# A change to a kernel

A Trainium2 kernel in Tile. Each change is traced through the code before it is run; then its result is given, and at the end why.

## The inputs

From the reference program:

~~~python
D_MODEL = 1024
BATCH = 1
SEQ = 1024
DEPTH = 1
CHUNK = 64
Q_BLOCK = 128
HEAD_DIM = 64
FOX_HEADS = 8
DSA_HEADS = 8
IDX_HEADS = 8
IDX_DIM = 32
TOPK_MAX = 256
ROPE_THETA = 500000.0
ROPE_FRACTION = 4
D_FF = 2816
N_SUBLAYERS = 3
NORM_EPS = 1e-6
FOX_WIDTH = FOX_HEADS * HEAD_DIM
DSA_WIDTH = DSA_HEADS * HEAD_DIM
IN_SIZES = (FOX_WIDTH, FOX_WIDTH, FOX_WIDTH, FOX_HEADS, DSA_WIDTH, HEAD_DIM, HEAD_DIM, IDX_HEADS * IDX_DIM, IDX_DIM, IDX_HEADS, D_MODEL, D_MODEL)
D_IN = sum(IN_SIZES)
kernel_name = 'hybrid_fox_dsa_macaron_block'
_drawn_inputs = setup_inputs
def setup_inputs(seed: int = 0) -> dict:
    key = jax.random.key(seed)
    ks = jax.random.split(key, 24)
    L = DEPTH
    def nrm(k, shape, fan_in, gain=1.0):
        return jax.random.normal(k, shape, jnp.float32) * (gain * fan_in ** -0.5)
    x = jax.random.normal(ks[0], (BATCH, SEQ, D_MODEL), jnp.float32)
    c = jax.random.normal(ks[1], (BATCH, D_MODEL), jnp.float32)
    offsets = jax.random.randint(ks[2], (BATCH, 1), 0, 1024) * CHUNK
    positions = (offsets + jnp.arange(SEQ, dtype=jnp.int32)[None, :]).astype(jnp.int32)
    ada_w = nrm(ks[3], (L, D_MODEL, 3 * N_SUBLAYERS * D_MODEL), D_MODEL, 0.5)
    ada_b = 0.02 * jax.random.normal(ks[4], (L, 3 * N_SUBLAYERS * D_MODEL), jnp.float32)
    norm_g = 1.0 + 0.05 * jax.random.normal(ks[5], (L, N_SUBLAYERS, D_MODEL), jnp.float32)
    ffn1_w1 = nrm(ks[6], (L, D_MODEL, D_FF), D_MODEL)
    ffn1_w3 = nrm(ks[7], (L, D_MODEL, D_FF), D_MODEL)
    ffn1_w2 = nrm(ks[8], (L, D_FF, D_MODEL), D_FF)
    w_in = nrm(ks[9], (L, D_MODEL, D_IN), D_MODEL)
    fox_f_bias = 2.0 + 0.1 * jax.random.normal(ks[10], (L, FOX_HEADS), jnp.float32)
    fox_qk_g = 1.0 + 0.05 * jax.random.normal(ks[11], (L, 2, HEAD_DIM), jnp.float32)
    dsa_qk_g = 1.0 + 0.05 * jax.random.normal(ks[12], (L, 2, HEAD_DIM), jnp.float32)
    w_br_fox = nrm(ks[13], (L, FOX_WIDTH, D_MODEL), FOX_WIDTH)
    w_br_dsa = nrm(ks[14], (L, DSA_WIDTH, D_MODEL), DSA_WIDTH)
    w_out = nrm(ks[15], (L, D_MODEL, D_MODEL), D_MODEL)
    ffn2_w1 = nrm(ks[16], (L, D_MODEL, D_FF), D_MODEL)
    ffn2_w3 = nrm(ks[17], (L, D_MODEL, D_FF), D_MODEL)
    ffn2_w2 = nrm(ks[18], (L, D_FF, D_MODEL), D_FF)
    return {'x': x, 'c': c, 'positions': positions, 'ada_w': ada_w, 'ada_b': ada_b,
            'norm_g': norm_g, 'ffn1_w1': ffn1_w1, 'ffn1_w3': ffn1_w3, 'ffn1_w2': ffn1_w2,
            'w_in': w_in, 'fox_f_bias': fox_f_bias, 'fox_qk_g': fox_qk_g, 'dsa_qk_g': dsa_qk_g,
            'w_br_fox': w_br_fox, 'w_br_dsa': w_br_dsa, 'w_out': w_out,
            'ffn2_w1': ffn2_w1, 'ffn2_w3': ffn2_w3, 'ffn2_w2': ffn2_w2}
def setup_inputs(seed=0):
    import zlib
    import numpy as np
    out = dict(_drawn_inputs(seed))
    spreads = {}
    factors = {'ada_b': 3.705, 'norm_g': 4.454, 'fox_f_bias': 64.0, 'fox_qk_g': 8.0, 'dsa_qk_g': 8.0}
    for name, (base, spread) in spreads.items():
        noise = np.random.default_rng([zlib.crc32(name.encode()), seed]).standard_normal(out[name].shape)
        drawn = base * np.exp(spread * noise) if base else spread * noise
        out[name] = jnp.asarray(drawn.astype(out[name].dtype))
    for name, factor in factors.items():
        out[name] = (out[name] * factor).astype(out[name].dtype)
    return out
~~~

## The kernel

This version passes the check below. Parts that the changes do not touch are left out, as marked.

~~~python
from bisect import insort
from contextlib import ExitStack
from copy import copy
from itertools import islice
from random import Random
import re
import numpy as np
import concourse.bass as bass
import concourse.tile as tile
from concourse import mybir
F32 = mybir.dt.float32
F32R = mybir.dt.float32r
BF16 = mybir.dt.bfloat16
F16 = mybir.dt.float16
# ... lines 15 to 20 left out
PSUM = bass.MemoryType.PSUM
DRAM = bass.MemoryType.DRAM
D = 1024
T = 1024
FF = 2816
NF = FF // 128
H = 512
# ... lines 28 to 35 left out
WIDTH = {BF16: 2, U16: 2, F16: 2}
def rearranged(shape, pattern, **sizes):
    left, right = ([g.strip("()").split() for g in re.findall(r"\([^)]*\)|\S+", side)] for side in pattern.split("->"))
    sizes = dict(sizes)
# ... lines 40 to 45 left out
class View:
# ... lines 47 to 55 left out
    def shape(self):
        shape, dt = list(self.tile.full), self.tile.dt
        for name, a, kw in self.ops:
# ... lines 59 to 69 left out
            elif name == "to_broadcast":
                shape = list(a[0])
            elif name == "rearrange":
                shape = rearranged(shape, *a, **kw)
            elif name == "bitcast":
                shape = shape[:-1] + [shape[-1] * WIDTH.get(dt, 4) // WIDTH.get(a[0], 4)]
                dt = a[0]
        return shape
    def region(self):
# ... lines 79 to 82 left out
        for j, n in zip(i if isinstance(i, tuple) else (i,), self.tile.full):
# ... lines 84 to 86 left out
            elif isinstance(j, int):
# ... lines 88 to 93 left out
        for name, a, kw in self.ops:
            t = t[a[0]] if name == "__getitem__" else getattr(t, name)(*a, **kw)
        return t
class LateTile(View):
    def __init__(self, pool, shape, dt, kw):
        self.tile, self.ops = self, ()
        self.pool, self.full, self.dt, self.kw, self.t = pool, list(shape), dt, kw, None
        self.key = (id(pool), kw.get("tag") or id(self))
        self.uses, self.log, self.slot, self.first = 0, [], None, None
    def real(self):
        if self.t is None:
            kw = self.kw
            if self.pool.own and kw.get("tag"):
                if self.slot is None:
                    free = self.pool.plan.slots(self)
                    free.sort()
                    self.slot = free.pop(0)[1]
                    free.append(((free[-1][0] if free else 0.0) + 1.0, self.slot))
                kw = dict(kw, tag=f"{kw['tag']}{self.slot}", bufs=1)
            self.t = self.pool.p.tile(self.full, self.dt, **kw)
        return self.t
class LatePool:
    def __init__(self, plan, p, space, own):
        self.plan, self.p, self.space, self.own = plan, p, space, own
    def reserve(self, shape, dt, tag, n):
        for i in range(n):
            self.p.tile(list(shape), dt, tag=f"{tag}{i}", name=tag, bufs=1)
    def tile(self, shape, dt, **kw):
        t = LateTile(self, shape, dt, kw)
        if not self.plan.on:
            t.real()
        return t
class Task:
    def __init__(self, i, engine, op, a, kw):
        self.i, self.engine, self.op, self.a, self.kw = i, engine, op, a, kw
        self.after, self.left, self.ready, self.new, self.placed = [], 0, 0.0, [], False
# ... lines 130 to 137 left out
class Plan:
    ENGINES = ("tensor", "vector", "scalar", "gpsimd", "sync")
    def __init__(self, tc):
        self.tc, self.on, self.tasks, self.behind, self.inorder = tc, False, [], 0, False
# ... lines 142 to 151 left out
    def together(self, took, *calls):
        if not self.on:
            for c in calls:
                self.issue("tensor", *c)
            return
        self.take("tensor", "together", calls[0][1], {}, calls, took)
    def take(self, engine, op, a, kw, calls=None, took=0.0):
# ... lines 159 to 161 left out
        t.rank, t.fixed = t.i + self.behind, self.inorder and engine == "sync"
        t.calls, t.took = calls or ((op, a, kw),), took
        self.tasks.append(t)
        writes, reads = [], []
        for _, b, w in t.calls:
            writes += [v for v in (b[0], w.get("accum_out")) if isinstance(v, View)]
            reads += [v for v in list(b[1:]) + [x for n, x in w.items() if n != "accum_out"] if isinstance(v, View)]
        before = set()
        for views, write in ((reads, False), (writes, True)):
            for v in views:
                r = v.region()
                for r2, j, w2 in v.tile.log:
                    if (write or w2) and j != t.i and all(p < q2 and p2 < q for (p, q), (p2, q2) in zip(r, r2)):
# ... lines 175 to 180 left out
        t.ready = max([getattr(v.tile, "written", 0.0) for v in reads] + [0.0])
        tiles = {id(v.tile): v.tile for v in reads + writes + self.wanted}
        self.wanted = []
        for x in tiles.values():
            if x.t is None and x.first is None:
                t.new.append(x)
                x.first = t.i
            elif x.t is None:
                before.add(x.first)
            x.uses += 1
        t.stored = op == "dma_start" and isinstance(a[0], View) and a[0].tile.pool.space == DRAM
        t.tiles = list(tiles.values())
        t.written = [v.tile for v in writes]
# ... lines 194 to 199 left out
        t.n, t.rows = int(np.prod(shape[1:])), shape[0]
# ... lines 201 to 209 left out
        elif engine == "vector":
            if op in ("tensor_scalar", "tensor_copy", "reciprocal"):
# ... lines 212 to 216 left out
        if engine == "tensor" and not took:
            m = a[2] if op == "matmul" else a[1]
            w = a[1].shape
            t.cols = int(np.prod(w[1:])) if a[1].tile.dt not in (BF16, F16) else 64
            t.exact = m.tile.dt in (F32R, BF16, F16) or any(o[0] == "bitcast" and F32R in o[1] for o in m.ops)
# ... lines 222 to 226 left out
    def close(self):
        self.on = False
        for x in self.kept.values():
            if x.slot is not None:
                self.slots(x).append((x.end, x.slot))
        self.kept = {}
    def slots(self, x):
        return self.done.setdefault(x.key, [(0.0, i) for i in range(x.kw.get("bufs", 1))])
    def length(self, t, e):
# ... lines 236 to 240 left out
        if e == "tensor":
            if t.took:
                return t.took, 0.23
            if t.exact:
                d = max(0.04, 0.003 + n / 2286.0)
                if t.cols == 128 and n < 256 and t.rows > 1:
                    d = 0.11
            elif t.op == "transpose":
                d = n / 1174.0
            else:
                d = max(0.224, 0.009 + n / (595.0 if t.rows > 1 else 1200.0))
            return d, 0.23
        more = "accum_out" in t.kw
        if e == "scalar":
            ap = sum(isinstance(t.kw.get(x), View) for x in ("bias", "scale"))
            start = 0.07 if isinstance(t.a[1], View) and t.a[1].tile.pool.space == PSUM else 0.11
            return start + n / 1200.0 + (0.14 if more else 0.0) + (0.06 if ap else 0.0), 0.16
        if e == "gpsimd":
            if t.op in ("tensor_scalar", "memset"):
                return 0.24 + n / 1190.0, 0.105
            return 0.06 + n / 440.0, 0.105
        if t.op == "tensor_tensor_scan":
            d = 0.15 + n / 480.0
        elif t.op == "tensor_tensor_reduce":
# ... lines 265 to 270 stand in the diff
            d = 0.07 + n / 960.0
        return max(0.2, d), 0.145
    def deadlines(self, slack):
        tasks = self.tasks
        at = 0.0
        ordered = sorted(tasks, key=lambda t: t.rank)
        for t in ordered:
# ... lines 278 to 280 left out
            t.due = at + slack
            if t.engine == "tensor":
                t.due = at
                at += t.len
# ... lines 285 to 291 left out
        for n, t in enumerate(ordered):
# ... lines 293 to 295 left out
        for t in ordered:
            for x in t.new:
                if not x.kw.get("tag"):
                    continue
                q = frees.setdefault(x.key, [])
                n = count.get(x.key, 0)
                if n < x.kw["bufs"]:
                    count[x.key] = n + 1
                elif q:
# ... lines 305 to 307 left out
            for i in ends.get(t.pos, ()):
                if i in born and id(born[i]) not in self.kept and born[i].kw.get("tag"):
                    frees.setdefault(born[i].key, []).append(i)
        for t in reversed(ordered):
# ... lines 312 to 314 left out
            for u in soft.get(t.pos, ()):
                d = min(d, u.due - t.len - t.lat)
            t.due = t.i - 1e5 if t.fixed else d
    def place(self, tie, noise, strict, spare, wide):
# ... lines 319 to 321 left out
        free, port, wire = dict(self.free), dict(self.port), self.wire
        done = {s: sorted(v) for s, v in self.done.items()}
        tiles = {id(x): x for t in tasks for x in t.tiles}
        uses, ends, writ, slots = ({i: f(x) for i, x in tiles.items()} for f in (
            lambda x: x.uses, lambda x: getattr(x, "end", 0.0), lambda x: getattr(x, "written", 0.0), lambda x: x.slot))
        waiting = {e: [] for e in self.ENGINES}
# ... lines 328 to 336 left out
        todo = sorted(range(len(tasks)), key=lambda i: tasks[i].rank)
        at, window = 0, self.window * wide // 200
        def room(t):
            when = 0.0
            if t.rank > low + window:
                return None
            for s, n, bufs in t.need:
                first = news[s][0] == t.i
                if not first and bufs <= max(strict, 1):
                    return None
                got = done[s]
                if len(got) < n + (0 if first else min(spare, bufs // 4)):
# ... lines 349 to 352 left out
        while len(order) < len(tasks):
            best = None
            while placed[todo[at]]:
                at += 1
            low = tasks[todo[at]].rank
# ... lines 358 to 398 left out
            for x in t.written:
# ... lines 400 to 417 left out
    def flush(self, keep=()):
# ... lines 419 to 422 left out
        for t in tasks:
            t.tagged = [x for x in t.new if x.kw.get("tag")]
# ... lines 425 to 439 left out
        end, order, self.free, self.port, self.wire, self.done, uses, ends, writ, slots = best
        for x in {id(x): x for t in tasks for x in t.tiles}.values():
            n = id(x)
            x.uses, x.end, x.written, x.slot = uses[n], ends[n], writ[n], slots[n]
# ... lines 444 to 446 left out
        with self.tc.manual_schedule():
            for s, _, t, e, _ in self.trace:
                for c in t.calls:
# ... lines 450 to 477 left out
def rsqrt(k, y, v, pool, tag, bufs=2):
# ... lines 479 to 482 left out
    for _ in range(3):
# ... lines 484 to 516 left out
def norm_apply(k, s, hf, x, rb, cs=range(8)):
# ... lines 518 to 552 left out
        self.parts = [room([128, D], f"d_{name}{x}") for x in "hl"]
# ... lines 554 to 638 left out
    hf, o = tk // 4, (tk % 4) * 128
# ... lines 640 to 652 left out
def rope_tables(k, pos_i, room, inv_t):
# ... lines 654 to 656 left out
    ang, kk, low, a2 = (room[:, i * n:i * n + n].rearrange("p (a b) -> p a b", a=8) for i in range(4))
# ... lines 658 to 687 left out
def rope(k, x, nh, cs, half, tmp, eng, tks=slice(0, 8)):
# ... lines 689 to 720 left out
def small_parts(k, p, tmp, ps_t):
# ... lines 722 to 753 left out
    for hf in range(2):
        pt = ps_t(F32)
# ... lines 756 to 762 left out
def index_scores(k, p, tmp, ps_t, ps2):
# ... lines 764 to 775 left out
    for hf in range(2):
        pt = ps_t(F32R)
        for b in range(4):
            nc.tensor.transpose(pt[:, b * 128:b * 128 + 128], iks[:, hf * 4 + b, :], k.ident_r)
        nc.vector.tensor_copy(ikt[:, hf * H:hf * H + H], pt.bitcast(F32))
    for h0 in (0, 2, 4, 6):
# ... lines 782 to 787 left out
        for h in range(h0, h0 + 2):
            iqt = p.tile([128, 768], F32R, tag="iqt", name="iqt", bufs=2)
            for c0, n in ((0, 4), (4, 2)):
                pt = ps_t(F32R)
                for b in range(n):
                    nc.tensor.transpose(pt[:, b * 128:b * 128 + 128], iqs[:, c0 + b, h - h0, :], k.ident_r)
                nc.scalar.activation(iqt[:, c0 * 128:(c0 + n) * 128], pt[:, :n * 128].bitcast(F32), AF.Copy)
            for qb in range(2, 8):
# ... lines 796 to 801 left out
                r = tmp.tile([128, T], F32, tag="ir", name="ir", bufs=2)
# ... lines 803 to 812 left out
def topk(k, tmp):
# ... lines 814 to 841 left out
    def halves(qb):
# ... lines 843 to 846 left out
        a = tmp.tile([128, T], U16, tag="tka", name="tka", bufs=1)[:, :n]
# ... lines 848 to 850 left out
    def signs(x, c):
        for qb in (7, 6, 5):
            j = tmp.tile([128, T], BF16, tag="tka", name="tks", bufs=1)[:, :(qb + 1) * 128]
# ... lines 854 to 863 left out
    def both():
# ... lines 865 to 871 left out
        for qb in (7, 6, 5):
            e = tmp.tile([128, T], U16, tag="tke", name="tke", bufs=1)[:, :(qb + 1) * 128]
# ... lines 874 to 887 left out
    for i, _ in enumerate(rounds()):
# ... lines 889 to 891 left out
    for _ in b:
        yield
def masks(k, tmp):
    nc = k.nc
    for qb in range(2, 8):
        w = (qb + 1) * 128
        t, s = k.thr[:, qb - 2:qb - 1], k.s[qb]
        e, y = (tmp.tile([128, T], BF16, tag="tk" + x, name="tk" + x, bufs=1)[:, :w] for x in "ey")
        g = tmp.tile([128, T], F32, tag="tkg", name="tkg", bufs=1)[:, :w]
        need = tmp.tile([128, 2], F32, tag="tkn", name="tkn", bufs=2)
        nc.vector.tensor_scalar(e, s, t, None, op0=ALU.is_gt, op1=ALU.add, accum_out=need[:, 0:1])
        nc.vector.tensor_scalar(need[:, 1:2], need[:, 0:1], -1.0, float(TOPK), op0=ALU.mult, op1=ALU.add)
        nc.vector.tensor_scalar(e, s, t, None, op0=ALU.is_equal)
        yield
        nc.vector.tensor_scalar(y, s, t, BIG, op0=ALU.is_lt, op1=ALU.mult)
        nc.vector.tensor_tensor_scan(g, e, e, 0.0, op0=ALU.add, op1=ALU.bypass)
        yield
        nc.vector.scalar_tensor_tensor(e, g, need[:, 1:2], e, op0=ALU.is_gt, op1=ALU.mult)
        k.mask[qb] = s.bitcast(BF16)[:, :w]
        nc.vector.scalar_tensor_tensor(k.mask[qb], e, BIG, y, op0=ALU.mult, op1=ALU.add)
        yield
# ... lines 913 to 938 left out
def natural_group(k, p, tmp, src, ptile, wide, normed=True, weight=2.5):
# ... lines 940 to 959 left out
def fox_group(k, p, tmp, src, i, ptile, wide=False):
# ... lines 961 to 983 left out
class Ahead:
    def __init__(self, k, parts, n):
        self.k, self.parts, self.q, self.n = k, list(parts), [], n
        self.fill(n)
    def fill(self, n):
        while self.parts and len(self.q) < n:
            src, cols, ring = self.parts.pop(0)
# ... lines 991 to 995 left out
def gates(k, ws, hf, tmp, ptile, fine=1, n=16):
    nc = k.nc
    for b in range(n):
        w = next(ws)
        tick(k)
        ps = ptile()
        for i, c in enumerate(proj_t(k, ps, w, hf)):
# ... lines 1003 to 1009 stand in the diff
        yield
    while k.tails:
        tick(k)
def last_gate(k, part, ptile):
    nc = k.nc
    w = {}
    for j in range(2):
        for n, d in enumerate(part.parts):
# ... lines 1018 to 1023 left out
    t = t512(k, name="gt")
    nc.scalar.activation(t, ps, AF.Tanh, scale=0.5)
    k.st.dma_start(k.d_gate[15, :, H:2 * H], t)
def value_scales(k, pt):
    nc = k.nc
    m, ps = k.vmax, pt(F32)
# ... lines 1030 to 1037 left out
    nc.vector.reciprocal(k.vs, ps[:, 256:258])
    nc.vector.tensor_scalar(k.vs, k.vs, 2.0 ** 14, None, op0=ALU.mult)
def v_stack(k, p, src, i):
# ... lines 1041 to 1043 left out
    for h in range(src.shape[2] // 64):
        x = src[:, :, h * 64:h * 64 + 64]
        v = p.tile([128, 8, 128], F16, tag="vst", name="vst", bufs=4)
# ... lines 1047 to 1050 left out
def turned(k, out, src, n, gain, ps_t):
    nc = k.nc
    nc.want(*out)
    rows = slice(0, n)
    for hf in range(2):
        pt = ps_t(F32)
        for b in range(4):
            nc.tensor.transpose(pt[rows, b * 128:b * 128 + 128], src(hf * 4 + b), k.ident)
        sl = slice(hf * H, hf * H + H)
        hi, lo = (t[rows, sl] for t in out)
        if gain is None:
            nc.scalar.activation(hi, pt[rows, :], AF.Copy)
            nc.vector.tensor_sub(lo, pt[rows, :], hi.bitcast(F32))
        else:
            nc.scalar.activation(hi, pt[rows, :], AF.Copy, scale=gain)
            nc.vector.scalar_tensor_tensor(lo, pt[rows, :], gain, hi.bitcast(F32), op0=ALU.mult, op1=ALU.subtract)
        if n == 64:
            for t in out:
                nc.gpsimd.tensor_scalar(t[64:128, sl], t[rows, sl].bitcast(F32), 1.0, 1.0, op0=ALU.mult, op1=ALU.mult)
        yield
def q_parts(k, src, gain, ps_t):
# ... lines 1072 to 1078 stand in the diff
def att_scores(k, p, heads, j, ps2):
# ... lines 1080 to 1086 stand in the diff
            n, m = chunks((qb + 1) * 128)
            if n == 1:
                t = ps2()
                ps[qb] = [t[:, 0:512], t[:, 512:1024]]
            else:
                ps[qb] = [ps2() for _ in heads]
            cs = slice(qb * 128, qb * 128 + 128)
            for i in range(n):
                for x, (qi, ki) in enumerate(((0, 0), (0, 1), (1, 0))):
                    for h, hd in enumerate(heads):
                        r = slice(h * 64, h * 64 + 64)
                        last = x == 2 and not (hd.diag and i == n - 1)
                        calls.append(("matmul", (ps[qb][h][:, i * 512:i * 512 + m], hd.q[qi][r, cs], hd.kk[ki][r, i * m:i * m + m]),
                                      dict(start=x == 0, stop=last)))
                    took += 0.004 + m / 2286.0
        for qb in qbs:
            n, m = chunks((qb + 1) * 128)
            e = (n - 1) * 512 + m
            for h, hd in enumerate(heads):
                if hd.diag:
                    calls.append(("matmul", (ps[qb][h][:, e - 128:e], k.ident_b, k.causal_b), dict(start=False, stop=True)))
                    took += 0.065
        nc.together(took, *calls)
        mn, c0, rows = p.tile([128, 8], F32, tag="mn", name="mn", bufs=4), 2 * len(qbs), {}
        for a, qb in enumerate(qbs):
# ... lines 1112 to 1127 stand in the diff
                t, r = rows[c], mn[:, c0 + c:c0 + c + 1]
                hi, lo = pp[:, o:o + w], pp[:, o + w:o + 2 * w]
# ... lines 1130 to 1159 stand in the diff
    c = int(not hds[0].diag)
    t = p.tile([64, H], F32, tag="yt", name="yt", bufs=2)
    nc.scalar.activation(t, py[64:128, :], AF.Copy, scale=k.vu[64:128, c:c + 1])
    nc.vector.scalar_tensor_tensor(t, py[0:64, :], k.vu[0:64, c:c + 1], t, op0=ALU.mult, op1=ALU.add)
    hds[0].st.dma_start(hds[0].y[:, j * 256:j * 256 + 256].rearrange("(h p) c -> p h c", h=2),
                        t.rearrange("p (h c) -> p h c", h=2))
    yield
# ... lines 1167 to 1170 left out
def fox_q(k, pr, ps_t):
    a, k.nat_k = (nat(k, k.d_qkv[i][:, :, pr * 128:pr * 128 + 128]) for i in range(2))
    yield
    yield from q_parts(k, lambda i: a[:, i, :], k.g_fq, ps_t)
def pair_heads(k, p, kind, pr, ps_t, out):
    nc = k.nc
    if kind == "fox":
        if pr > 0:
            yield from fox_q(k, pr, ps_t)
        b = k.nat_k
        yield from k_parts(k, p, lambda i: b[:, i, :], 128, k.g_fk, ps_t)
        t = nat(k, k.d_qkv[2][:, :, pr * 128:pr * 128 + 128])
        v = v_stack(k, p, t, 0)
    else:
        t = nat(k, k.d_dq[:, :, pr * 128:pr * 128 + 128])
        yield
        yield from q_parts(k, lambda i: t[:, i, :], None, ps_t)
    heads = []
    for h in range(2):
        hd = Head()
        hd.q = k.qs
        hd.y = out[pr]
        hd.st = nc.gpsimd if kind == "dsa" and pr == 3 else nc.sync
# ... lines 1194 to 1200 stand in the diff
        else:
            hd.kk = k.dks
            hd.addend = lambda qb: k.mask[qb]
            hd.v = lambda b, n: k.dvs[:, b, 0:n]
        heads.append(hd)
    yield
    k.ready = heads
def attention(k, p, kind, npairs, out, ps2, ps_t, ps_y):
    pend = ()
    yield from pair_heads(k, p, kind, 0, ps_t, out)
    for pr in range(npairs):
        heads = k.ready
        prep = pair_heads(k, p, kind, pr + 1, ps_t, out) if pr + 1 < npairs else iter(())
        order = (3, 2, 1, 0) if kind == "dsa" and pr == npairs - 1 else (0, 1, 2, 3)
        for j in order:
            yield from att_scores(k, p, heads, j, ps2)
            if pend:
                yield from att_values(k, p, *pend, ps_y)
            next(prep, None)
            next(prep, None)
            pend = ([copy(hd) for hd in heads], j)
        for _ in prep:
            pass
    yield from att_values(k, p, *pend, ps_y)
# ... lines 1225 to 1259 left out
        for _ in range(10):
# ... lines 1261 to 1273 left out
class ModQuarter:
# ... lines 1275 to 1277 left out
    def load(self, g):
        k, n = self.k, self.N
        t = t512(k, name="mraw")
        c0 = self.i * D + self.q * n
        k.nc.sync.dma_start(t.rearrange("p (a n) -> p a n", a=2),
                            k.ada_w[g * 256:g * 256 + 256, c0:c0 + n].rearrange("(a p) n -> p a n", p=128))
        self.raws += [t[:, 0:n], t[:, n:2 * n]]
    def add(self):
        k, nc = self.k, self.k.nc
        acc = t512(k, name="macc")[:, 0:self.N]
        for kc, t in enumerate(self.raws):
# ... lines 1289 to 1294 left out
    def row(self):
        k, nc = self.k, self.k.nc
        t = self.bank()[0:1, 0:self.N]
        for kc, r in enumerate(self.raws):
# ... lines 1299 to 1308 left out
    gens, on, n = list(gens), [], 0
# ... lines 1310 to 1317 left out
def mod_done(k, i, t, b0, n):
    nc = k.nc
    m = k.mod[:, i * 8 + b0:i * 8 + b0 + n]
    nc.vector.tensor_add(m, t[:, 0:n], k.ada_b[:, i * 8 + b0:i * 8 + b0 + n])
    s, j = i // 3, i % 3
    c8 = slice(s * 8 + b0, s * 8 + b0 + n)
    if j == 1:
        nc.vector.scalar_tensor_tensor(k.A[:, c8], m, 1.0, k.ng[:, c8], op0=ALU.add, op1=ALU.mult)
    elif j == 2:
        nc.vector.tensor_scalar(k.G[:, c8], m, 0.5, None, op0=ALU.mult)
PAIRS = NF // 2
class Operands:
# ... lines 1330 to 1351 left out
    def first(self):
        for c0 in (0, 4):
            for c in range(4):
                self.block(c0 + c)
            yield
    def second(self):
# ... lines 1358 to 1397 left out
class UpPair:
    def __init__(self, k, i, w13, wq, bank, d_g, any_):
# ... lines 1400 to 1402 left out
        self.ahead, self.early, self.first = [], 0, False
# ... lines 1404 to 1426 left out
        on = ps is not None
# ... lines 1428 to 1432 left out
    def tile(self):
        return t512(self.k, name="z")
# ... lines 1435 to 1543 left out
class Down:
    ORDER = (("a11", "b11", None), ("a12", "b21", "s3"), ("s2", "t2", "s2"), ("a11", "t3", "s1"), ("a22", "t4", "s4"),
             ("a21", "t1", None), ("a12", "b22", None))
    BANKS, APART = "xxyxxyy", {0: 2, 3: 2, 5: 2, 6: 3}
# ... lines 1548 to 1615 left out
    def run(self, steps={}):
        k = self.k
        for p, (first, _, early) in enumerate(self.ORDER):
# ... lines 1619 to 1628 left out
            def mms(d, q):
                w, m = ops[q]
                c = slice(d * 128, d * 128 + 128)
                mm3(k, ps[d], w[0][:, c], w[1][:, c], *m, new and q == 0, q == PAIRS - 1, skip_group_check=True)
            together = PAIRS - self.APART.get(p, 0)
            for q in range(PAIRS):
                for f in steps.get((p, q), ()):
# ... lines 1636 to 1641 left out
                w = self.wq.split(self.a[first][q])
# ... lines 1643 to 1645 left out
                if q < together:
                    for d in range(4):
                        mms(d, q)
            for d in range(4):
                for q in range(together, PAIRS):
# ... lines 1651 to 1659 left out
def half_weight(k, src, j, home):
    return split_halves(k, src.parts, j) if isinstance(src, Pre) else k.wq.split(k.wq.raw(src, j, home))
class Merged:
# ... lines 1663 to 1684 left out
    def late(self, name):
        for t in self.raw.get(name, ()):
            self.pair(name, t)
def branches(k, wbr, pt1, steps):
    nc = k.nc
    y = [[], []]
    def load_y(br):
        for hf in range(2):
            for pr in range(4):
                t = k.h_tile(hf, F32)
                nc.sync.dma_start(t, k.d_y[br][pr][:, hf * H:hf * H + H])
# ... lines 1696 to 1699 left out
    for c in range(4):
# ... lines 1701 to 1703 left out
        for key in sorted(keys, key=lambda x: x[2] if c else x[0]):
# ... lines 1705 to 1712 left out
            for kb in range(4):
                mm3(k, q, *part4([w[br][i]], kb), *y[hf][br * 4 + kb], kb == 0, kb == 3)
            nc.vector.scalar_tensor_tensor(t, t, 1.0, q, op0=ALU.add, op1=ALU.mult)
        r = [[None] * 2 for _ in range(2)]
        for hf in range(2):
# ... lines 1718 to 1722 left out
        for f in steps.get(c, ()):
            f()
    return m
def mixer_out(k, m, x, wout, sums, pt1, steps):
    nc = k.nc
    todo = [(p, d) for p in range(7) for d in range(4)]
    ready = []
    def load(n):
        if n < len(todo):
            p, d = todo[n]
            src = {0: wout[d][:, :H], 1: wout[d][:, H:], 4: wout[4 + d][:, H:]}.get(p)
# ... lines 1734 to 1740 left out
    for p, (_, name) in enumerate(SEVEN):
        b = m.b[name]
        for n in {1: ("t4",), 2: ("t1",), 3: ("b22",)}.get(p, ()):
            m.late(n)
        w = []
        for d in range(4):
            for f in steps.get((p, d), ()):
# ... lines 1748 to 1753 left out
            def mms(d, q, kbs):
                for kb in kbs:
                    mm3(k, q, *part4([w[d]], kb), *b[kb], p in (0, 3) and kb == 0, kb == 3, skip_group_check=True)
# ... lines 1757 to 1770 left out
def weave(*gens):
    n = max(c for _, c in gens)
    at = [0] * len(gens)
    for i in range(n):
        for j, (g, c) in enumerate(gens):
            while at[j] * n < (i + 1) * c:
                next(g, None)
                at[j] += 1
    for g, _ in gens:
        for _ in g:
            pass
# ... lines 1782 to 1788 left out
    for _ in gen:
        pass
def at(main, gen, steps):
    for i, w in enumerate(main):
# ... lines 1793 to 1795 left out
    for _ in gen:
        pass
def behind(nc, gen, n):
    while True:
        nc.behind = n
        done = next(gen, gen) is gen
        nc.behind = 0
        if done:
            return
        yield
# ... lines 1806 to 1813 left out
def chain(*gens):
    for g in gens:
        yield from g
def layer(tc, xT, c, pos, ada_w, ada_b, ng, inv, w13a, w2a, w_a, w_f, w_q, w_g, fb, fg, dg, wbr, wout, w13b, w2b, out):
    with ExitStack() as es:
        k = K()
        k.nc = nc = Plan(tc)
        def pool(stack, name, own=False, **kw):
            if kw.get("space") != DRAM:
                kw["reuse_waits"] = "tile"
            return LatePool(nc, stack.enter_context(tc.tile_pool(name=name, bufs=1, **kw)), kw.get("space"), own)
        k.c = pool(es, "const")
        pool(es, "edge", side="right").reserve([128, 24], F32, "edge", 1)
# ... lines 1827 to 1831 left out
        cst = lambda shape, dt, nm: k.c.tile(shape, dt, name=nm)
        def const_in(shape, nm, src, eng=nc.sync):
            t = cst(shape, F32, nm)
# ... lines 1835 to 1840 left out
        k.ones_col = cst([128, 1], F32, "ones_col")
        nc.vector.memset(k.ones_col, 1.0)
        k.ones_r = cst([128, 1], F32R, "ones_r")
        nc.vector.tensor_copy(k.ones_r, k.ones_col)
        k.ident = cst([128, 128], F32, "ident")
        k.ident_r = cst([128, 128], F32R, "ident_r")
        k.ident_b = cst([128, 128], BF16, "ident_b")
        k.causal_b = cst([128, 128], BF16, "causal_b")
        k.mod = cst([128, 72], F32, "mod")
        k.A = cst([128, 24], F32, "A")
        k.G = cst([128, 24], F32, "G")
        k.vmax = cst([128, 18], F32, "vmax")
        k.vs = cst([128, 2], F32, "vs")
        k.vu = cst([128, 2], F32, "vu")
        k.hh, k.hl = [None] * 2, [None] * 2
        k.tails, k.now = [], 0
        k.lo_eng, k.st = nc.gpsimd, nc.gpsimd
        dram = lambda shape, nm: dp.tile(shape, F32, name=nm)
        d_x = dram([8, 128, T], "d_x")
        d_row = [[dram([1, H], f"d_row{i}{h}") for h in range(2)] for i in range(9)]
        room = dram
        runs = lambda w, j, a, n: w[:, j, :, a:a + n].rearrange("i p n -> p i n")
        w_f = [[Pre(k, [runs(w_f, j, c * 384 + i * 128, 128) for c in range(2)], room, f"wf{i}{j}") for j in range(4)] for i in range(3)]
        w_q = [Pre(k, [runs(w_q, j, c * 256, 256) for c in range(2)], room, f"wq{j}") for j in range(4)]
# ... lines 1865 to 1869 left out
        k.d_f = dram([8, T], "d_f")
        k.d_qkv = [dram([128, 8, H], f"d_qkv{i}") for i in range(3)]
        k.d_dq = dram([128, 8, H], "d_dq")
        k.d_gate = dram([16, 128, T], "d_gate")
        k.d_y = [[dram([128, T], f"d_y{b}{i}") for i in range(4)] for b in range(2)]
# ... lines 1875 to 1878 left out
        with ExitStack() as ph:
# ... lines 1880 to 1884 left out
            pp = pool(ph, "ps1", True, space=PSUM)
            bank = lambda: pp.tile([128, H], F32, tag="b", name="b", bufs=4)
# ... lines 1887 to 1889 left out
            seed_banks(k, pp, z)
# ... lines 1891 to 1898 left out
            for q in pairs[:2]:
                q.first = True
# ... lines 1901 to 1941 left out
            pre = chain(*(w.steps() for g in (w_f[0], w_f[1], w_q, w_g[0:6], w_f[2], w_g[6:16]) for w in g))
# ... lines 1943 to 1999 left out
            second = ops.second()
            more = lambda: next(second, None)
# ... lines 2002 to 2017 left out
            rest = up_all(k, pairs, head, [], {2: [more], 4: [more], 6: [more]}, lambda: down.loads(down.LEAD), chain(consts(), rest),
                          (nc.vector, nc.vector), True, lambda n: n % 2, pre)
            steps = {(5, 4): [lambda: stats(0)], (5, 6): [lambda: h0(range(4))], (5, 8): [lambda: h0(range(4, 8))]}
            steps.update({(5, c): steps.get((5, c), []) + [lambda c=c: load_wa(c - 1)] for c in range(1, 9)})
            def more_mod():
                nc.behind = 150
                next(rest, None)
                next(pre, None)
                nc.behind = 0
# ... lines 2027 to 2042 left out
            def first(tk):
# ... lines 2044 to 2048 left out
            first(0)
            first(1)
            first(2)
            first(3)
# ... lines 2053 to 2058 left out
            nc.behind = 100
            k.early = [load_w(k, w_f[0][i], D) for i in range(3)]
            nc.behind = 0
            nc.behind = 100
            for _ in chain(*(ModHalf(k, *i, bank).steps(d_row) for i in [])):
                pass
            nc.behind = 0
# ... lines 2066 to 2080 left out
        fox = ExitStack()
        fp = pool(fox, "fox", True, side="right")
        nc.on, nc.window = True, 600
        with ExitStack() as ph:
            ip = pool(ph, "idx", True)
            pp = pool(ph, "ps2", True, space=PSUM)
            pj = lambda: pp.tile([128, H], F32, tag="pj", name="pj", bufs=2)
            pt = lambda dt: pp.tile([128, H], dt, tag="pt", name="pt", bufs=2)
            p2 = lambda: pp.tile([128, T], F32, tag="p2", name="p2", bufs=2)
# ... lines 2090 to 2092 left out
            small_parts(k, ip, ip, pt)
            g0 = chain(fox_group(k, fp, fp, w_f[0], 0, pj), fox_group(k, fp, fp, w_f[1], 1, pj))
            mm = lambda name, dt=F32: ip.tile([128, H], dt, tag="mm", name=name, bufs=3)
            extra = chain(*(ModHalf(k, *i, lambda: pt(F32), mm).steps(d_row) for i in [(6, 1), (7, 1)]))
            weave((index_scores(k, ip, ip, pt, p2), 9), (g0, 18), (behind(nc, extra, 150), 88))
# ... lines 2098 to 2100 left out
            parts = []
            for w in (w_q, w_g[0:6], w_f[2], w_g[6:16]):
                parts += [(x, D, r5) for x in w]
            ws = Ahead(k, parts + [(w_g[b], D, r2) for b in range(2)], 3)
            nc.flush(k.hh[0] + k.hl[0] + k.hh[1] + k.hl[1] + [t for w in ws.q for t in w])
        k.ap0 = pool(s3, "att0", True)
        with ExitStack() as ph:
# ... lines 2108 to 2110 left out
            gt = gates(k, ws, 0, tp, pj, 2)
            g1 = chain(dq_group(k, fp, fp, tp, ws, pj), islice(gt, 30), fox_group(k, fp, fp, ws, 2, pj, True), gt)
            tm = lambda name: tp.tile([128, H], F32, tag="mm", name=name, bufs=4)
            k.homes["mm"] = (tp, "mm", 4)
            side = chain(sums(k, wout, tm, d_sum), *(w_b[d].steps() for d in ()))
            main = at(at(g1, fox_q(k, 0, lambda dt: pj()), (78, 96, 106)), behind(nc, side, 200), range(20, 20 + 3 * 20, 3))
            beside(behind(nc, topk(k, tp), 100), 66, main, 131.0)
            nc.flush(k.hh[1] + k.hl[1] + k.qs + [k.nat_k] + [t for w in ws.q for t in w])
        ws.parts, ws.n = [(w_g[b], D, r2) for b in range(2, 15)], 1
        fox.close()
        s1.close()
# ... lines 2122 to 2132 stand in the diff
                t = nat(k, k.d_dkv)
                k.dvs = v_stack(k, ap, t[:, :, 64:128], 1)[0]
# ... lines 2135 to 2141 stand in the diff
        s2.close()
        d_x2 = dram([8, 2, 128, H], "d_x2")
        pp = pool(es, "ps5", True, space=PSUM)
        bank = lambda: pp.tile([128, H], F32, tag="b", name="b", bufs=4)
        with ExitStack() as ph:
            ph.callback(h1s.close)
            hp[0] = pool(ph, "h0b", True)
# ... lines 2149 to 2157 left out
            rp.reserve([128, 40], F32, "edge", 1)
# ... lines 2159 to 2161 left out
            k.seed_bank = lambda: pp.tile([128, H], F32, tag="y", name="y", bufs=4)
# ... lines 2163 to 2185 left out
            halves = [ops.first(), ops.second()]
# ... lines 2187 to 2207 left out
            up_all(k, pairs, 3, [(i, n) for i in range(3) for n in range(4)],
                   {1: [lambda: stats(1)], 3: [lambda: spread(1)], 4: [first1], 12: [next1], 14: [next1], 16: [next1],
                    18: [next1]}, lambda: down.loads(down.LEAD), chain(iter([None] * 20), last), (nc.vector, nc.vector))
# ... lines 2211 to 2225 left out
def layout(x, c, positions, ada_w, ada_b, norm_g, ffn1_w1, ffn1_w3, ffn1_w2, w_in, fox_f_bias, fox_qk_g, dsa_qk_g,
# ... lines 2227 to 2230 left out
    pr = lambda w, i: w[:, i * 128:(i + 1) * 128]
    return {
        "xT": con(x[0].T.reshape(8, 128, T)),
        "c": con(c[0].reshape(8, 128).T),
        "pos": con(positions[0].reshape(8, 128).T),
        "ada_w": con(ada_w[0]),
        "ada_b": con(ada_b[0].reshape(72, 128).T),
        "ng": con(norm_g[0].reshape(24, 128).T),
# ... lines 2239 to 2242 left out
        "w_f": np.stack([_nat(np.concatenate([pr(fq, i), pr(fk, i), pr(fv, i)], 1)) for i in range(4)]),
# ... lines 2244 to 2246 left out
        "fg": con(np.concatenate([fox_qk_g[0], fox_qk_g[0]], 1).T),
# ... lines 2248 to 2253 left out
def kernel(**inputs):
# ... lines 2255 to 2261 left out
    args.append(nc.dram_tensor("out_dram", (8, 128, T), F32, kind="ExternalOutput").ap())
# ... lines 2263 to 2265 left out
    got = np.asarray(r.results[0]["out_dram"]).reshape(D, T)
    return np.ascontiguousarray(got.T)[None]
~~~

## The check

Each version is built for the chip and then run in the instruction-level simulator with its race detector on. The run must end, and the outputs must be finite and agree with the reference within bounds. A version can fail by a data race, a semaphore race, a deadlock, NaN or inf, wrong values, a read of memory that it has not written, or a refusal by the build. The simulator fills memory that was never written with NaN and refuses most reads of bytes that still belong to an earlier tile. Tile gives a tile its slot at its first write; tiles of one tag take their slots in the order in which the code first writes them, while other ready work may be reordered; a deadlock over slots is found when the kernel is built. The race detector takes semaphore waits and drains, with what follows from them, as order. Queue order serves between TensorE's matmuls and transposes, except in the row-tile case below; on another engine it does not order a compute instruction's write after an earlier compute instruction's read, whatever the distance. It also counts as data races, when nothing orders them, two engines on one PSUM bank and 32-partition quadrant, reads included; two matmuls from different row tiles of one tiling mode into one bank and quadrant; and two Pool instructions in which different Q7 cores both read or both write the same 16 partitions, the cores being counted from each operand's start partition. A wait on an engine's compute instruction covers its earlier compute instructions. Most reads of SBUF or PSUM bytes last written under another tensor's name are refused, padding included.

## Change 1, to the kernel above

~~~diff
--- before.py
+++ after.py
@@ -265,6 +265,8 @@
             d = 0.075 + n / 960.0
         elif t.op == "scalar_tensor_tensor" or more:
             d = 0.13 + n / 960.0
+        elif n <= 4 and t.written[0].kw.get("name") == "mn":
+            return 0.1, 0.145
         elif t.op == "tensor_scalar" and t.port:
             d = 0.075 + n / 1920.0
         else:
@@ -1003,7 +1005,7 @@
             if i % fine == fine - 1:
                 tick(k)
                 yield 0.6 if b < 2 else 1.06
-        t = tmp.tile([128, H], F32, tag="gt", name="gt", bufs=2)
+        t = tmp.tile([128, H], F32, tag="gt", name="gt", bufs=2 if not hf else 1)
         nc.scalar.activation(t, ps, AF.Tanh, scale=0.5)
         st = nc.gpsimd if hf and b == n - 1 else nc.sync
         later(k, 2, lambda b=b, t=t, st=st: st.dma_start(k.d_gate[b, :, hf * H:hf * H + H], t))
@@ -1072,7 +1074,7 @@
     k.qs = [k.ap0.tile([128, T], F32R, tag="qs", name="qs", bufs=4) for _ in range(2)]
     yield from turned(k, k.qs, src, 128, gain, ps_t)
 def k_parts(k, p, src, n, gain, ps_t):
-    k.ks = [p.tile([128, T], F32R, tag="kst", name="kst", bufs=4) for _ in range(2)]
+    k.ks = [p.tile([128, T], F32R, tag="r", name="kst", bufs=22) for _ in range(2)]
     yield from turned(k, k.ks, src, n, gain, ps_t)
 class Head:
     pass
@@ -1080,7 +1082,7 @@
     nc = k.nc
     n0 = 2 * j + 1
     for hd in heads:
-        hd.t = p.tile([128, 30, 128], F16, tag="T", name="T", bufs=4)
+        hd.t = [p.tile([128, 16, 128], F16, tag="r", name="T", bufs=22) for _ in range(1 if j < 2 else 2)]
     for qbs in ((2 * j, 2 * j + 1),) if j < 2 else ((2 * j,), (2 * j + 1,)):
         ps, calls, took = {}, [], 0.42
         for qb in qbs:
@@ -1112,16 +1114,17 @@
             w = (qb + 1) * 128
             for h, hd in enumerate(heads):
                 c = 2 * a + h
-                t = rows[c] = p.tile([128, T], F32, tag="pr", name="pr", bufs=4)
+                t = rows[c] = p.tile([128, T], F32, tag="r", name="pr", bufs=22)
                 v = ps[qb][h][:, None, :w] if w <= 512 else sview(ps[qb][h], w)
                 nc.vector.tensor_tensor_reduce(pview(t, w), v, pview(hd.addend(qb), w), op0=ALU.add, op1=ALU.min,
                                                scale=1.0, scalar=3e38, accum_out=mn[:, c:c + 1])
                 nc.scalar.activation(t[:, :w], t[:, :w], AF.Exp, scale=-1.0, bias=mn[:, c:c + 1], accum_out=mn[:, c0 + c:c0 + c + 1])
         yield
-        nc.vector.reciprocal(mn[:, c0:2 * c0], mn[:, c0:2 * c0])
-        nc.gpsimd.tensor_scalar(mn[:, c0:2 * c0], mn[:, c0:2 * c0], 32768.0, 1.0, op0=ALU.mult, op1=ALU.mult)
+        r = mn[:, c0:2 * c0]
+        nc.vector.reciprocal(r, r)
+        nc.vector.tensor_scalar(r, r, 32768.0, None, op0=ALU.mult)
         for h, hd in enumerate(heads):
-            pp = p.tile([128, 2 * T], F16, tag="pp", name="pp", bufs=3)
+            pp = p.tile([128, 2 * T], F16, tag="r", name="pp", bufs=22)
             o = 0
             for a, qb in enumerate(qbs):
                 w, c = (qb + 1) * 128, 2 * a + h
@@ -1130,30 +1133,34 @@
                 nc.scalar.activation(hi, t[:, :w], AF.Copy, scale=r)
                 nc.vector.scalar_tensor_tensor(lo, t[:, :w], r, hi, op0=ALU.mult, op1=ALU.subtract)
                 o += 2 * w
-            b0 = 2 * n0 if qbs[0] % 2 else 0
-            nc.sync.dma_start_transpose(hd.t[:, b0:b0 + o // 128, :], pp[:, :o])
+            nc.sync.dma_start_transpose(hd.t[qbs[0] % 2][:, 0:o // 128, :], pp[:, :o])
         yield
 def att_values(k, p, hds, j, ps_y):
     nc = k.nc
     py = ps_y()
     n0 = 2 * j + 1
-    def part(h, low, kb):
-        first = n0 * low + kb
-        second = 2 * n0 + (n0 + 1) * low + kb
+    def parts(h, low, kb):
         out = py[0:64 if low else 128, h * 256:h * 256 + 256].rearrange("p (a b) -> p a b", a=2)
-        if kb < n0:
-            return out, hds[h].t[:, first:second + 1:second - first, :]
-        return out[:, 1:2, :], hds[h].t[:, second:second + 1, :]
+        t = hds[h].t
+        if j < 2:
+            first, second = n0 * low + kb, 2 * n0 + (n0 + 1) * low + kb
+            if kb < n0:
+                return [(out, t[0][:, first:second + 1:second - first, :])]
+            return [(out[:, 1:2, :], t[0][:, second:second + 1, :])]
+        at = [(n0 + q) * low + kb for q in range(2)]
+        return [(out[:, q:q + 1, :], t[q][:, at[q]:at[q] + 1, :]) for q in range(2) if kb < n0 + q]
     for g in range(j + 1):
         todo = [(0, 0, 0), (0, 0, 1), (0, 1, 0), (1, 0, 0), (1, 1, 0), (1, 0, 1), (1, 1, 1), (0, 1, 1)]
         calls = []
-        for low, i, h in todo:
-            out, x = part(h, low, 2 * g + i)
-            calls.append(("matmul", (out, hds[h].v(2 * g + i, 64 if low else 128), x),
-                          dict(start=g == 0 and not calls, stop=g == j and len(calls) in (4, 7), skip_group_check=True)))
+        for n, (low, i, h) in enumerate(todo):
+            kb = 2 * g + i
+            for out, x in parts(h, low, kb):
+                calls.append(("matmul", (out, hds[h].v(kb, 64 if low else 128), x),
+                              dict(start=g == 0 and not calls, stop=g == j and n in (4, 7), skip_group_check=True)))
         if g == 0:
-            nc.together(0.241, *calls[:2])
-            calls = calls[2:]
+            n = 2 if j < 2 else 4
+            nc.together(0.241, *calls[:n])
+            calls = calls[n:]
         for _, a, kw in calls:
             nc.tensor.matmul(*a, **kw)
         yield
@@ -1194,7 +1201,7 @@
         hd.diag = kind == "fox"
         if kind == "fox":
             hd.kk = k.ks
-            f = p.tile([128, T], F32, tag="f", name="f", bufs=4)
+            f = p.tile([128, T], F32, tag="r", name="f", bufs=22)
             nc.sync.dma_start(f, k.d_f[2 * pr + h:2 * pr + h + 1, :].to_broadcast([128, T]))
             hd.addend = lambda qb, f=f: f
             hd.v = lambda b, n, v=v[h]: v[:, b, 0:n]
@@ -2122,11 +2129,10 @@
         with ExitStack() as ph:
             ap = pool(ph, "att", True)
             ap.reserve([128, 8], F32, "mn", 4)
-            ap.reserve([128, 30, 128], F16, "T", 4)
             mp = pool(ph, "masks", True)
             pp = pool(ph, "ps3", True, space=PSUM)
-            p2 = lambda: pp.tile([128, T], F32, tag="p2", name="p2", bufs=2)
-            pt = lambda dt: pp.tile([128, H], dt, tag="pt", name="pt", bufs=2)
+            p2 = lambda: pp.tile([128, T], F32, tag="p2", name="p2", bufs=3)
+            pt = lambda dt: pp.tile([128, H], dt, tag="py", name="pt", bufs=2)
             py = lambda: pp.tile([128, H], F32, tag="py", name="py", bufs=2)
             value_scales(k, pt)
             def dsa():
@@ -2135,7 +2141,7 @@
                 yield from k_parts(k, ap, lambda b: t[:, b, 0:64], 64, None, pt)
                 k.dks = k.ks
                 yield from attention(k, ap, "dsa", 4, k.d_y[1], p2, pt, py)
-            weave((chain(attention(k, ap, "fox", 4, k.d_y[0], p2, pt, py), dsa()), 361), (behind(nc, masks(k, mp), 600), 48),
+            weave((chain(attention(k, ap, "fox", 4, k.d_y[0], p2, pt, py), dsa()), 217), (behind(nc, masks(k, mp), 600), 48),
                   (behind(nc, gates(k, ws, 1, ap, py, 1, 15), 200), 135))
             nc.flush(k.hh[1] + k.hl[1])
         s3.close()
~~~

### Trace

1. Hunks in order.
 - `length`: a cost of `0.1, 0.145` for small vector ops on tiles named "mn".
 - `gates`: `gt` has one buffer when `hf` is 1.
 - `k_parts`, `att_scores`, `pair_heads`: tags kst, T, pr, pp and f merge into tag "r" with 22 buffers. `hd.t` becomes a list of one or two `[128, 16, 128]` F16 tiles.
 - The scaling by 32768 moves from GpSimd to VectorE.
 - The transpose target becomes `hd.t[qbs[0] % 2]`.
 - `att_values`: `parts` may return two pieces; `together` takes 2 or 4 calls.
 - Pools: the "T" reservation goes; `p2` has 3 buffers; `pt` shares tag "py" with `py`.
 - `weave` count 361 becomes 217.

2. `length`. Does `t.written[0]` always exist? `take` fills `t.written` from the outputs that are views, and a vector op writes a tile in `b[0]`. The pair has the same form as `return max(0.2, d), 0.145`. It only alters estimates, so the schedule changes but not the dependencies.

3. `gt` with one buffer. The store is handed to `later(k, 2, ...)`. Is it emitted before the next activation claims the only slot? The next trip calls `tick(k)` once, then one tick per `proj_t` step since `fine` is 1. The count 135 for 15 gates gives nine steps per gate, that is eight inner yields and one final. The store of gate b is thus a task before the activation of gate b+1. If the last one were still in `k.tails` at the end, `while k.tails` would drain it. The one-buffer order is satisfiable.

4. Sizes under tag "r". kst, pr and f are 1024 × 4 bytes = 4096; pp is 2048 × 2 = 4096; T is 16 × 128 × 2 = 4096. All slots are equal, so no shape overruns one. Total 22 × 4 = 88 KiB, against 16 + 30 + 16 + 12 + 16 = 90 KiB before, and `gt` drops 2 KiB. Space shrinks.

5. Does the transposed data fit? j = 0: widths 128 and 256, `o` = 768, 6 blocks. j = 1: 384 and 512, `o` = 1792, 14 blocks. j = 2: 640 gives 10 blocks and 768 gives 12. j = 3: 14 and 16 blocks. All are at most 16, and `pp[:, :o]` is at most 2048 columns. The index `qbs[0] % 2` is 0 for the joint case and 0 then 1 for the split case, matching list lengths 1 and 2. The elements stay 2-byte and the issuer stays `nc.sync`, so there is still one transpose stream here.

6. Reads of T. For j = 1, `n0` = 3, the largest index is 6 + 4 + 3 = 13, inside 14. For j = 0 it is 2 + 2 + 1 = 5, inside 6. For j = 3, `n0` = 7: q = 0 reaches 7 + 6 = 13 of 14; q = 1 reaches 8 + 7 = 15 of 16. The guard `kb < n0 + q` drops q = 0 at kb = 7. Each block is hi at kb and lo at (n0 + q) + kb, as `pp` packs hi then lo. No unwritten block is read.

7. Does splitting a product in two break accumulation? The Trainium skill's PSUM page says a start matmul clears the written bits of its whole bank over the quadrants it touches, and later matmuls overwrite clear columns. At g = 0, j = 2 the first call is h = 0, q = 0, 128 partitions, so all four quadrants clear. Calls two to four are h0 q1, h1 q0, h1 q1, with `start` false on clear columns, so they overwrite. These first writes touch disjoint columns; `n = 2 if j < 2 else 4` puts all four into one `together`. Every later call meets columns already written and adds. Low calls with 64 output rows come after, on the same columns. The `stop` at n = 4 and n = 7 falls at g = j with kb = n0, where exactly one piece exists.

8. Do retained heads lose T? `pend` holds `copy(hd)`, and `att_scores` rebinds `hd.t` to a new list rather than changing the old one. The earlier copy keeps its tiles.

9. Can 22 slots run out in program order? During fox j = 3: keys 2 + 2 for the next pair, f 2 + 2, T of j = 2 four, T of j = 3 four, pr two, pp at most two: 20. At j = 1 or j = 0: keys and f at most 8, T of the previous j at most 4 and T of this j 2, pr 4, pp 2: 20. In dsa only two keys remain. Program order fits. A reordered schedule keeps spare slots through `min(spare, bufs // 4)`; the search itself is partly left out, but its emission order gives explicit slots with `bufs=1`.

10. PSUM. Three p2 tiles take 6 banks and two py take 2: exactly 8. Who holds a py slot? `attention` runs `att_values` to its end before `next(prep)`, so that stream holds one, either `py` or `pt`. `gates` holds one across its yields. Two in all, so program order needs no third. `value_scales` uses its tile before the weave. Tiles of differing name in a bank are separated by slot release, which waits for the accessors, so TensorE writes follow evacuating reads. The two heads' row tiles still go to separate banks: `t[:, 0:512]` and `t[:, 512:1024]`, or separate tiles.

11. The moved scaling. `r` is `mn[:, c0:2 * c0]`, at most 8 columns, written by the Exp's `accum_out` before. `tensor_scalar(r, r, 32768.0, None, op0=ALU.mult)` has the form of the line on `k.vs`. The VectorE page says a same-engine read after write needs a semaphore; Tile generates these from the tracked access. The later rebinding of `r` in the loop takes one column of the scaled result. The value is the same.

12. `weave` 217. Counting yields: fox 3 + 4 × 26 = 107, dsa keys 2, its first heads 4, its attention 104: 217. Are masks set before dsa reads `k.mask[qb]`? `masks` yields 18 times at 48 per 217, finishing near step 81, before dsa starts near 107. That is earlier than under 361. Gates finish with attention instead of trailing it.

13. Weighing. No step reached a failure. The riskiest new access is the split write at j ≥ 2 into a bank opened by one start, closed by `nc.together(0.241, *calls[:n])` with four calls. The remaining doubt is slot pressure on "r" and on the shared "py" under reordering, which the unseen search decides. The forecast is a pass.

Verdict before the run: it passes the check (chance of passing: 83 in 100).

### Result

The version passed the check. It also gave the right result on a Trainium2 chip.

## Why change 1 passed

A near version deadlocked:

~~~text
DeadlockException: Deadlock detected!
Tile pr_10354 (needed by I-10355, InstCustomDveAnt from kernel.py::151) is waiting for a slot of tag 'pr2' of pool 'att' (bufs=1); all of that tag's slots are held by pr_10287.
Tile p2_10389 (needed by I-10390, InstMatmult from kernel.py::151) is waiting for a slot of tag 'p20' of pool 'ps3' (bufs=1); all of that tag's slots are held by p2_10303.
If the tiles on a line above must be live at the same time, raise bufs= for their tag or give some of them another tag.
  line 2266, in kernel: with tile.TileContext(nc) as tc:
~~~

From that version to this one (the hunks that bear on the fault; 10 others are left out):

~~~diff
--- before.py
+++ after.py
@@ -110,5 +110,5 @@
                     self.slot = free.pop(0)[1]
                     free.append(((free[-1][0] if free else 0.0) + 1.0, self.slot))
-                kw = dict(kw, tag=f"{kw['tag']}{self.slot % {'pr':4,'T':4,'pp':3,'mn':4}.get(kw['tag'],99)}", bufs=1)
+                kw = dict(kw, tag=f"{kw['tag']}{self.slot}", bufs=1)
             self.t = self.pool.p.tile(self.full, self.dt, **kw)
         return self.t
@@ -1110,10 +1110,10 @@
                     took += 0.065
         nc.together(took, *calls)
-        mn, c0, rows = p.tile([128, 8], F32, tag="mn", name="mn", bufs=8), 2 * len(qbs), {}
+        mn, c0, rows = p.tile([128, 8], F32, tag="mn", name="mn", bufs=4), 2 * len(qbs), {}
         for a, qb in enumerate(qbs):
             w = (qb + 1) * 128
             for h, hd in enumerate(heads):
                 c = 2 * a + h
-                t = rows[c] = p.tile([128, T], F32, tag="pr", name="pr", bufs=8)
+                t = rows[c] = p.tile([128, T], F32, tag="r", name="pr", bufs=22)
                 v = ps[qb][h][:, None, :w] if w <= 512 else sview(ps[qb][h], w)
                 nc.vector.tensor_tensor_reduce(pview(t, w), v, pview(hd.addend(qb), w), op0=ALU.add, op1=ALU.min,
~~~

The easiest place to break is slot reuse in pool 'att', now that `kst`, `T`, `pr`, `pp` and `f` draw on one tag. A tile's slot number is set by `flush`, or by `real` from `self.pool.plan.slots(self)`, a list as long as the `bufs` given for the tag, and `kw = dict(kw, tag=f"{kw['tag']}{self.slot}", bufs=1)` turns each number into one real slot. With `tag="r"` and `bufs=22`, the plan's 22 slots are 22 real slots, all of 4096 bytes, so an order found free by the plan is free for Tile too.

The near version broke that match. It planned `pr` with `bufs=8`, but named the slot with `self.slot % {'pr':4,...}`. Planned slots 2 and 6 both became 'pr2', with one buffer.

The message fits this: pr_10354 waits for 'pr2', held by pr_10287. Likely the planned order put the write of pr_10354 ahead of a remaining use of pr_10287. p2_10389's wait for 'p20', held by p2_10303, is likely the other part of the cycle; the message does not print the linking instructions.

The rule comes from the code and the message: two planned slots must not become one real slot.

The trace in hindsight. The forecast was right. Step 9 decided it: a peak of 20 of 22 slots in program order, and "explicit slots with `bufs=1`". Recounted at fox j = 3: keys 4, f 4, T 4 + 4, pr 2, pp 2, which is 20. Step 11's "at most 8 columns" holds as a bound; the largest `r` is 4 columns.

Step 12's 217 recounts as 107 + 2 + 4 + 104, and masks end near 81.

Step 3 rests on left-out `later`, `tick` and `proj_t`; step 9's reordering on the left-out search in `place`. Step 12's remark on the gates rests on `proj_t` too; its count of 217 rests on printed lines, those of `dsa` included. The result settles the doubt over "r" and "py" for the emitted schedule, and the chip run gave the right values.

To carry over. When planned slots are mapped to Tile tags, check that the map is one to one: the plan's `bufs` for a tag must equal the number of distinct real slots its names produce. When tags are merged, also recount the peak of live tiles against the new `bufs`.
